# A change to a kernel

A Trainium2 kernel in raw Bass. Each change is traced through the code before it is run; then its result is given, and at the end why.

## The inputs

From the reference program:

~~~python
D_MODEL = 1024
BATCH = 1
SEQ = 512
DEPTH = 2
N_EVEN = (DEPTH + 1) // 2
N_ODD = DEPTH // 2
GDN_HEAD_DIM = 128
GDN_WIDTH = D_MODEL // 2
GDN_HEADS = GDN_WIDTH // GDN_HEAD_DIM
CONV_K = 4
CHUNK = 64
S5_WIDTH = D_MODEL - GDN_WIDTH
S5_GROUP = 16
S5_GROUPS = S5_WIDTH // S5_GROUP
S5_STATE = 64
SB_HEAD_DIM = 128
SB_HEADS = D_MODEL // SB_HEAD_DIM
QBLOCK = 128
FFN_HIDDEN = -(-8 * D_MODEL // (3 * 256)) * 256
EVEN_IN = 4 * GDN_WIDTH + 2 * GDN_HEADS + S5_WIDTH
NORM_EPS = 1e-6
kernel_name = "hybrid_gdn_s5_stickbreak_adaln"
~~~

The reference program's inputs, by name, type and shape:

~~~text
x: float32 [1, 512, 1024]
c: float32 [1, 1024]
ada_w: float32 [2, 1024, 6144]
ada_b: float32 [2, 6144]
norm_mix_w: float32 [2, 1024]
norm_ffn_w: float32 [2, 1024]
ffn_w_in: float32 [2, 1024, 5632]
ffn_w_out: float32 [2, 2816, 1024]
hy_w_in: float32 [1, 1024, 2568]
hy_conv_w: float32 [1, 4, 1536]
hy_a_log: float32 [1, 4]
hy_dt_bias: float32 [1, 4]
hy_head_norm_w: float32 [1, 128]
s5_lam_re: float32 [1, 32, 64]
s5_lam_im: float32 [1, 32, 64]
s5_log_dt: float32 [1, 32]
s5_b_re: float32 [1, 32, 64, 16]
s5_b_im: float32 [1, 32, 64, 16]
s5_c_re: float32 [1, 32, 16, 64]
s5_c_im: float32 [1, 32, 16, 64]
s5_d: float32 [1, 512]
s5_glu_w: float32 [1, 512, 512]
s5_glu_b: float32 [1, 512]
hy_w_out: float32 [1, 1024, 1024]
sb_w_in: float32 [1, 1024, 3072]
sb_w_out: float32 [1, 1024, 1024]
final_norm_w: float32 [1024]
~~~

## The kernel

This version passes the check below. Parts that the changes do not touch are left out, as marked.

~~~python
from contextlib import ExitStack
import numpy as np
import concourse.bass as bass
from concourse import mybir
F32 = mybir.dt.float32
F32R = mybir.dt.float32r
I32 = mybir.dt.int32
ALU = mybir.AluOpType
ACT = mybir.ActivationFunctionType
AX = mybir.AxisListType
P = 128
T = 512
D = 1024
KT = D // P
# ... lines 15 to 17 left out
NH = 4
# ... lines 19 to 26 left out
B_U, B_QKV, B_Z, B_GLU, B_OUT0, B_FF0 = 0, 4, 16, 20, 24, 32
FF_UNITS = 2 * (HALVES[0] + HALVES[1]) + 2 * 16
B_SB = B_FF0 + FF_UNITS
# ... lines 30 to 50 left out
def trunk(nc, x, c, ada_w, ada_b, norm_mix_w, norm_ffn_w, ffn_w_in, ffn_w_out, hy_w_in, hy_conv_w,
# ... lines 52 to 55 left out
    with ctx:
        base = -(-nc.sbuf_base // 64) * 64
        def at(name, offset, shape, dt=F32):
            return nc.alloc_sbuf_tensor_at(name, shape, dt, offset=base + round(offset * KB))
# ... lines 60 to 63 left out
        hn_hi = at("hn_hi", 64, [P, KT, T], F32R)
        hn_lo = at("hn_lo", 80, [P, KT, T], F32R)
        ff_hi = at("ff_hi", 96, [P, 12, T], F32R)
        ff_lo = at("ff_lo", 120, [P, 12, T], F32R)
        ada1_in = [at(f"ada1_in{s}", 144 + 12 * s, [P, 3072]) for s in range(2)]
        ada1_acc = at("ada1_acc", 168, [P, 3072])
# ... lines 70 to 86 left out
        m_pair, u_pair = (t[:, :, :].rearrange("p (i two) m -> p i two m", two=2) for t in (m_in, u_rows))
# ... lines 88 to 94 left out
        pw_re, pw_im = (at(n, 176.25 + 0.5625 * i, [P, SC + 1, PAIRS])
                        for i, n in enumerate(("pw_re", "pw_im")))
        f_co = at("f_co", 177.375, [P, 2, PAIRS])
        y_s5 = at("y_s5", 162, [P, 4, SC, NC])
# ... lines 99 to 104 stand in the diff
            return at(name, offset, [P, NH, TT, P])
        cq, ck, cv = (conv[:, w_, :, :].rearrange("p h (c i) -> p h c i", c=TT) for w_ in range(3))
# ... lines 107 to 122 left out
        out_tok = at("out_tok", 64, [P, TT, D])
# ... lines 124 to 128 left out
        ident, ones, triu, tril, below = (small(n, [P, P])
# ... lines 130 to 133 left out
        S = at("S", 194.5, [P, NH, P])
# ... lines 135 to 166 left out
        CONV, NMIX, NFFN, NFIN, GLUB, HNW = 0, 48, 64, 80, 88, 92
        banks = ctx.enter_context(nc.psum_tensor("banks", [P, 8, T], F32))
        bank = [banks[:, i, :] for i in range(8)]
# ... lines 170 to 172 left out
        def sem(name):
            return ctx.enter_context(nc.semaphore(name))
        raw_in = [sem(f"raw{s}_loaded") for s in range(2)]
        hi_done, lo_done = sem("weights_hi_done"), sem("weights_lo_done")
        block_done, block_free = sem("block_done"), sem("block_free")
# ... lines 178 to 183 left out
        xn_tok, xn_t, xn_done = sem("x_normed"), sem("x_normed_turned"), sem("x_normed_copied")
        ada0_ld = [sem(f"ada0_loaded{s}") for s in range(2)]
# ... lines 186 to 191 stand in the diff
        sq_done, sq_added, ss_done = sem("squares_ready"), sem("squares_added"), sem("mean_square_ready")
        sd_done, diag_done, rb_done = sem("norm_root_ready"), sem("norm_diag_ready"), sem("norm_rows_ready")
# ... lines 194 to 210 left out
        g_done, gc_sum, gc_diff, gates = (sem(n) for n in (
# ... lines 212 to 223 left out
        o_done, o_sq_done, o_root, on_done, mo_hi_done, mo_done = (sem(n) for n in (
# ... lines 225 to 262 left out
        def _(sp):
            def load_slot(n, s, views, first=False):
                if not first:
                    sp.wait_ge(lo_done, n - 1)
                for dst, src in views:
                    sp.dma_start(dst, src).then_inc(raw_in[s], 16)
            def cols(wt, col, k=KT, width=256):
                def views(s):
                    half = k // 2
                    dst = raw[s][:, 0:k * width].rearrange("p (k m) -> p k m", k=k)
                    src = wt[:, bass.ds(col, width)].rearrange("(k p) m -> p k m", p=P)
                    return [(dst[:, 0:half, :], src[:, 0:half, :]), (dst[:, half:k, :], src[:, half:k, :])]
                return views
            def ada0_tile(part, t):
                n = 8 * part + t
                if n >= 18:
                    sp.wait_ge(ada_used, n - 1)
                src = ada_w[0].rearrange("(p t) n -> p t n", t=8)[:, t, part * D:(part + 1) * D]
                sp.dma_start(ada0_in[n % 2][:, :], src).then_inc(ada0_ld[n % 2], 16)
            x_rows = x[0].rearrange("(t p) d -> p t d", p=P)
            for t in range(TT):
                sp.dma_start(x_tok[:, t, :], x_rows[:, t, :]).then_inc(x_in, 16)
            w = hy_w_in[0]
            U0 = 4 * W + 2 * NH
            for g in range(8):
                rows = ada_w[0].rearrange("(p t) n -> p t n", t=8)[:, 2 * (g % 4):2 * (g % 4) + 2, :]
                sp.dma_start(ada_first[g // 2][:, 2 * (g % 2):2 * (g % 2) + 2, :],
                             rows[:, :, (g // 4) * D:(g // 4 + 1) * D]).then_inc(first_ld[g], 16)
# ... lines 291 to 295 left out
            sp.wait_ge(hn_done, KT)
            sp.dma_start(skip[:, :, :].rearrange("p g h -> p (g h)"), s5_d.to_broadcast([GH, W]))\
              .then_inc(skip_in, 16)
            for t in range(4):
                sp.wait_ge(block_free, B_U + t + 1)
# ... lines 301 to 303 left out
            sp.wait_ge(u_out, 64)
# ... lines 305 to 307 left out
            for n in range(5, 8):
                load_slot(n, n % 2, cols(w, 256 * (n - 2))(n % 2))
            sp.wait_ge(v_done, 1)
            for t in range(8):
                ada0_tile(2, t)
                if t % 4 == 3:
                    load_slot(8 + t // 4, t // 4, cols(w, 256 * (6 + t // 4))(t // 4))
            for t in range(2):
                ada0_tile(3, t)
            for t in range(2, 7):
                ada0_tile(3, t)
            sp.wait_ge(k_done, 8)
            sp.wait_ge(skip_done, 1)
            for j in range(1, SC):
                sp.dma_start(m_in[j * GH:(j + 1) * GH, :, j * GH:P],
                             m_in[0:GH, :, 0:P - j * GH]).then_inc(m_done, 16)
            ada0_tile(3, 7)
            for s in range(2):
# ... lines 326 to 350 stand in the diff
                    def in_slots(i):
                        for s in range(2):
                            sp.wait_ge(lo_done, slot + 2 * i + s - 1)
                            dst = raw[s][:, :].rearrange("p (k two m) -> p k two m", k=KT, two=2)
                            for two in range(2):
                                src = ffn_w_in[layer][:, bass.ds(two * F + (first + s) * P + i * 256, P)]
                                sp.dma_start(dst[:, :, two, :], src.rearrange("(k p) m -> p k m", p=P))\
                                  .then_inc(raw_in[s], 16)
                    with sp.Fori(0, n_f // 2) as i:
                        in_slots(i)
                    slot += n_f
                    rows = ffn_w_out[layer][first * P:(first + n_f) * P, :]
                    with sp.Fori(0, 2) as i:
                        for s in range(4):
                            load_slot(slot + 4 * i + s, s % 2,
                                      cols(rows, 512 * i + 128 * s, k=n_f, width=P)(s % 2))
                    slot += 8
                    first += n_f
            ffn(0, 16)
            with sp.Fori(0, 2) as i:
                for pair in range(2):
                    for kind in range(3):
                        s = (3 * pair + kind) % 2
                        load_slot(54 + 6 * i + 3 * pair + kind, s,
                                  cols(sb_w_in[0], kind * D + 256 * pair + 512 * i)(s))
            early, late = sb_w_out[0][0:6 * P, :], sb_w_out[0][6 * P:8 * P, :]
            with sp.Fori(0, 2) as i:
                for s in range(2):
                    load_slot(66 + 2 * i + s, s, cols(early, 512 * i + 256 * s, k=6)(s))
            for s in range(2):
                load_slot(70 + s, s, cols(late, 512 * s, k=2, width=512)(s))
            ffn(1, 72)
            for t in range(TT):
                if t < 3:
                    sp.wait_ge(tok_dve, t + 1)
                else:
                    sp.wait_ge(tok_act, 1)
                sp.dma_start(out[0].rearrange("(t p) d -> p t d", p=P)[:, t, :],
                             out_tok[:, t, :]).then_inc(out_sem, 16)
            sp.wait_ge(out_sem, 16 * TT)
        @block.tensor
        def _(pe):
            def pass3(o, lh, ll, rh, rl, first, last):
# ... lines 394 to 400 stand in the diff
                for k in range(k_tiles):
                    if last_tile is not None and k == k_tiles - 1:
# ... lines 403 to 408 stand in the diff
            def four_blocks(slot, unit, rhs_hi, rhs_lo, k_tiles=KT, first=False):
                for s in range(2):
                    slot_ready(slot + s)
                    for j in range(2):
                        r = 2 * s + j
# ... lines 414 to 420 stand in the diff
                        pe.wait_ge(block_free, unit + two - 3)
                mh, ml = halves_of(whi[0]), halves_of(wlo[0])
                for k in range(KT):
                    pe.wait_ge(hn_done, 8 * n + k + 1)
                    for two in range(2):
                        last = pass3(bank[pair[two]][:, :], mh[:, k, two, :], ml[:, k, two, :], hn_hi[:, k, :],
# ... lines 427 to 439 stand in the diff
                for c_ in range(TT):
                    pe.matmul(bank[6][:, c_:c_ + 1], sq_sum[:, c_ * P:(c_ + 1) * P],
                              ones[:, 0:1], start=False, stop=False)
                pe.wait_ge(sq_done, 8 * n)
                for c_ in range(TT):
                    last = pe.matmul(bank[6][:, c_:c_ + 1], last_sq[:, c_ * P:(c_ + 1) * P],
                                     ones[:, 0:1], start=False, stop=c_ == TT - 1)
# ... lines 447 to 460 stand in the diff
                    for k in range(KT):
                        m = 8 * (part + n) + k
                        last = pe.matmul(bank[b][:, m:m + 1], acc[:, k * P:(k + 1) * P], ones[:, 0:1],
                                         start=True, stop=True)
                last.then_inc(mod_sum, 1)
# ... lines 466 to 470 left out
            def shift_tile(t):
                pe.wait_ge(first_ld[t // 2], 16)
                if t == 0:
                    pe.wait_ge(c_ready, 1)
                    pe.wait_ge(sq_zero, 1)
                    pe.matmul(bank[4][:, 0:KT], ones[:, :], sq_sum[:, 0:KT], start=True, stop=False)
# ... lines 477 to 506 left out
            pe.wait_ge(ada_used, 8)
# ... lines 508 to 538 left out
            def w_turned(first, n):
                pe.wait_ge(wt_done, 2)
                pe.wait_ge(ba_copied, 1)
                for q in range(first, first + n):
# ... lines 543 to 546 left out
                        pe.wait_ge(w_done, q - 2)
                    for r in range(4):
                        i = 4 * (q % 4) + r
# ... lines 550 to 562 stand in the diff
            pe.wait_ge(w_done, 8)
            pe.wait_ge(g_abs, 1)
            pe.wait_ge(u_in, 16 * SC)
            for part in range(2):
                for hb in range(2):
                    b = 4 + 2 * part + hb
                    for r in range(8):
                        for par in range(2):
                            i = 8 * hb + r
                            last = pe.matmul(bank[b][64 * par:64 * par + 64, r * NC:(r + 1) * NC],
                                             w_in[2 * part + hb][:, r, 64 * par:64 * par + 64],
                                             u_rows[:, 2 * i + par, :], start=True, stop=True)
                    last.then_inc(p_sum, 1)
            def squares_summed(w_, heads):
                for hd in heads:
                    pe.wait_ge(qk_sq, NH * w_ + hd + 1)
                    for c_ in range(TT):
                        last = pe.matmul(bank[6 - w_][:, TT * hd + c_:TT * hd + c_ + 1],
                                         tmp_o[hd % 2][:, c_ * P:(c_ + 1) * P], ones[:, 0:1],
                                         start=True, stop=True)
                    last.then_inc(qk_sum, 1)
            def taps():
# ... lines 585 to 589 left out
                pe.wait_ge(block_free, B_QKV + 6)
                for r in range(4):
                    for q, b in enumerate(TAP_BANKS):
                        pe.matmul(bank[b][0:48, r * P:(r + 1) * P], both_re[:, 4 * q + r, :],
                                  v_re[:, 4 * q + r, 0:SC, :], start=True, stop=False)
                    for q, b in enumerate(TAP_BANKS):
# ... lines 596 to 599 left out
            def gate_sums():
# ... lines 601 to 604 left out
                pe.matmul(bank[7][:, 356:372], ones[:, :], gl, start=True, stop=True).then_inc(gc_sum, 1)
            def after_third():
                squares_summed(1, (0, 1))
                gate_sums()
            blocks_then(4, B_QKV + 4, {2: lambda: squares_summed(0, (0, 1))})
# ... lines 610 to 620 stand in the diff
                    pe.wait_ge(drained[q % 4], q // 4)
                for c_ in range(n):
# ... lines 623 to 630 left out
            pe.wait_ge(mod_done, 2)
# ... lines 632 to 675 left out
                mul("d2t", hd, Da, DaT)
            for hd in range(NH):
# ... lines 678 to 683 stand in the diff
                mul("d4t", hd, Db, DbT)
            for hd in range(NH):
                wait_drained(pe, "d4t", hd)
                wait_drained(pe, "x1", hd)
                mul("x2", hd, DaT, X)
# ... lines 689 to 696 stand in the diff
                mul("x3", hd, DbT, X)
            pe.wait_ge(ys_done, 1)
            pe.wait_ge(mod_done, 3)
            four_blocks(10, B_GLU, ys_hi, ys_lo, k_tiles=4)
# ... lines 701 to 732 left out
            for c_ in range(TT):
                for hd in range(NH):
                    if c_ == 0:
# ... lines 736 to 740 left out
                        pe.wait_ge(block_free, B_OUT0)
# ... lines 742 to 747 left out
                for hd in range(NH):
# ... lines 749 to 752 left out
                    if c_ == TT - 1:
                        last.then_inc(o_done, 1)
# ... lines 755 to 770 left out
            for r in range(4):
                if r == 2:
# ... lines 773 to 777 left out
                    slot_ready(13)
# ... lines 779 to 783 left out
            for r in range(4, 8):
                if r % 2 == 0:
                    slot_ready(12 + r // 2)
                mixed(r, s5_half + gdn_half).then_inc(block_done, 1)
            norm(1)
            def to_tokens(k):
                pe.wait_ge(h_scaled, 8 * 4 + k + 1)
                if k >= 2:
                    pe.wait_ge(fin_copied, k - 1)
                for t in range(TT):
# ... lines 794 to 802 stand in the diff
                            pe.wait_ge(block_free, unit + 4 * i + r - 3)
                            mh = whi[s][:, :].rearrange("p (k two m) -> p k two m", k=KT, two=2)
                            ml = wlo[s][:, :].rearrange("p (k two m) -> p k two m", k=KT, two=2)
# ... lines 806 to 816 stand in the diff
                    else:
                        with pe.Fori(0, n_f // 2) as i:
# ... lines 819 to 827 stand in the diff
                            slot_ready(slot + m)
                            pe.wait_ge(block_free, unit + 2 * m - 3)
                            gemm(s, s % 2, 0, ff_hi, ff_lo, n_f, P, units=2,
                                 last_tile=unit if m == 0 else None)
# ... lines 832 to 838 stand in the diff
                            gemm(s, s % 2, 0, ff_hi, ff_lo, n_f, P, units=2,
# ... lines 840 to 846 stand in the diff
                s, unit = (p_ + kind) % 2, B_SB + 6 * p_ + m
                if j == 0:
                    slot_ready(54 + 3 * p_ + kind)
                pe.wait_ge(block_free, unit - 1)
                mh = whi[s][:, :].rearrange("p (k m) -> p k m", k=KT)
                ml = wlo[s][:, :].rearrange("p (k m) -> p k m", k=KT)
                if kind < 2:
                    for k in range(KT):
                        last = pass3(bank[7 - j][:, :], mh[:, k, j * P:(j + 1) * P],
                                     ml[:, k, j * P:(j + 1) * P], hn_hi[:, k, :], hn_lo[:, k, :],
                                     k == 0, k == KT - 1)
                else:
                    for tt in range(2):
                        t0 = (2 * j + tt) * P
                        for k in range(KT):
                            last = pass3(bank[7 - j][:, tt * 256:(tt + 1) * 256],
                                         hn_hi[:, k, t0:t0 + P], hn_lo[:, k, t0:t0 + P],
# ... lines 864 to 867 left out
            def scores(hd):
                if hd % 2 == 0:
                    pe.wait_ge(block_free, B_SB + 3 * hd + 6)
# ... lines 871 to 903 left out
            def first_heads(m, ks=range(6)):
# ... lines 905 to 907 left out
                if 0 in ks:
                    pe.wait_ge(block_free, B_OUT1 + m - 1)
                mh = whi[s][:, 0:1536].rearrange("p (k m) -> p k m", k=6)
                ml = wlo[s][:, 0:1536].rearrange("p (k m) -> p k m", k=6)
                for k in ks:
                    last = pass3(bank[7 - j][:, :], mh[:, k, j * P:(j + 1) * P],
                                 ml[:, k, j * P:(j + 1) * P], ff_hi[:, k, :], ff_lo[:, k, :],
# ... lines 915 to 917 left out
            def last_heads(m):
                s = m // 4
                if m % 4 == 0:
                    slot_ready(70 + s)
# ... lines 922 to 924 left out
                for k in range(2):
                    last = pass3(bank[b][:, :], mh[:, k, c_], ml[:, k, c_], ff_hi[:, 6 + k, :],
                                 ff_lo[:, 6 + k, :], m < 6 and k == 0, k == 1)
                if m % 2 == 0:
# ... lines 929 to 936 stand in the diff
                a, b = 2 * p_, 2 * p_ + 1
                project(p_ + 1, 0)
# ... lines 939 to 982 left out
        def _(act):
# ... lines 984 to 1030 left out
            act.activation(rstd[:, :], ss[:, :], ACT.Sqrt, bias=EPS_C, scale=1.0 / D).then_inc(sd_done, 1)
# ... lines 1032 to 1048 left out
            def hi(n, s, width=2048, first=False):
# ... lines 1050 to 1052 left out
                act.activation(whi[s][:, 0:width], raw[s][:, 0:width], ACT.Copy).then_inc(hi_done, 1)
            def hi_at(n0, i, per, s, width=2048):
                act.wait_ge(raw_in[s], 32 * (n0 // 2 + 1) + 16 * per * i)
                act.wait_ge(block_done, 2 * (n0 - 1) + 2 * per * i)
                act.activation(whi[s][:, 0:width], raw[s][:, 0:width], ACT.Copy).then_inc(hi_done, 1)
# ... lines 1058 to 1064 left out
            def norm(n, shift):
                norm_root(n)
                norm_hi(n, shift)
            def square(value, n, m, i=None):
                at_ = m if i is None else m + 4 * i
                act.wait_ge(block_free, value)
# ... lines 1071 to 1081 left out
            for r in range(4):
                act.wait_ge(block_done, B_U + r + 1)
                act.activation(u_perm[:, r, :, :], perm(bank[r]), ACT.Copy).then_inc(block_free, 1)
# ... lines 1085 to 1088 left out
            def squares(n):
                hd, w_ = n % NH, n // NH
# ... lines 1091 to 1093 left out
                act.activation(tmp_o[hd % 2][:, :], conv[:, w_, hd, :], ACT.Square).then_inc(qk_sq, 1)
            def qkv(i):
# ... lines 1096 to 1101 left out
                def silu(r):
                    act.wait_ge(block_free, B_QKV + 4 * i + r + 1)
# ... lines 1104 to 1152 left out
            act.wait_ge(gc_diff, 1)
# ... lines 1154 to 1177 left out
            for r in range(4):
                act.wait_ge(block_done, B_Z + 4)
                act.activation(z_act[:, r, :], bank[r], ACT.Silu).then_inc(block_free, 1)
# ... lines 1181 to 1198 left out
            for r in range(4):
# ... lines 1200 to 1202 left out
                act.activation(tmp[r % 2][:, :], bank[r], ACT.Sigmoid,
                               bias=vb[:, GLUB + r:GLUB + r + 1]).then_inc(block_free, 1)
# ... lines 1205 to 1214 left out
            for hd in range(NH):
                act.wait_ge(o_done, hd + 1)
# ... lines 1217 to 1231 left out
            def ffn(layer, slot, unit, n):
                act.preload_act_table(ACT.Silu)
                hidden = FT * layer
                for half, n_f in enumerate(HALVES):
                    with act.Fori(0, n_f // 2) as i:
                        for s in range(2):
                            m = hidden + 2 * i + s
                            act.wait_ge(block_done, unit + 4 * i + 2 * s + 1)
# ... lines 1240 to 1244 left out
                    slot, unit, hidden = slot + n_f, unit + 2 * n_f, hidden + n_f
# ... lines 1246 to 1262 left out
                    slot, unit = slot + 8, unit + 16
# ... lines 1264 to 1269 left out
            def projected(p_, m):
# ... lines 1271 to 1273 left out
                if kind < 2:
                    act.activation(sb_qk[:, kind, n + j, :], bank[b], ACT.Copy,
                                   scale=float(P) ** -0.5 if kind == 0 else 1.0).then_inc(block_free, 1)
                else:
                    act.activation(sb_v[:, 2 * j:2 * j + 2, n:n + 2, :],
                                   bank[7 - j].rearrange("p (t h d) -> p t h d", t=2, h=2), ACT.Copy)\
                       .then_inc(block_free, 1)
# ... lines 1281 to 1301 left out
            def out_hi(hd):
                act.wait_ge(sb_o, hd + 1)
                act.activation(ff_hi[:, hd, :], bank[hd % 2], ACT.Copy).then_inc(sbo_hi, 1)
# ... lines 1305 to 1344 left out
            for m in range(KT):
                if m < 2:
                    act.wait_ge(out_added, m + 1)
                else:
                    act.wait_ge(block_free, B_OUT1 + 6 + m - 1)
# ... lines 1350 to 1358 left out
            act.activation(rstd[:, :], ss[:, :], ACT.Sqrt, bias=EPS_C, scale=1.0 / D).then_inc(sd_done, 1)
# ... lines 1360 to 1362 left out
        def _(dve):
# ... lines 1364 to 1401 left out
            def ada0_tile(part, t):
                n = 8 * part + t
                acc = ada0_acc[part % 2]
                if n == 6:
                    dve.wait_ge(c_ready, 1)
                if t == 0 and part % 2 == 0 and part > 0:
                    dve.wait_ge(mod_sum, part // 2)
# ... lines 1409 to 1414 stand in the diff
                if t == 0 or n == 6:
                    TS(acc[:, :], src, c_act[:, t:t + 1], None, MUL).then_inc(ada_used, 7 if n == 6 else 1)
                else:
                    dve.wait_ge(ada_used, n)
                    STT(acc[:, :], src, c_act[:, t:t + 1], acc[:, :], MUL, ADD)\
                        .then_inc(ada_used, 1)
# ... lines 1421 to 1427 stand in the diff
                TTO(sq_sum[:, :], sq_sum[:, :], sq[:, :], ADD).then_inc(sq_added, 1)
            def lo(n, s, width=2048):
                dve.wait_ge(hi_done, n + 1)
                TTO(wlo[s][:, 0:width], raw[s][:, 0:width], whi[s][:, 0:width].bitcast(F32), SUB)\
                    .then_inc(lo_done, 1)
            def lo_half(n, half):
                dve.wait_ge(hi_done, n + 1)
                s, c_ = n % 2, slice(1024 * half, 1024 * half + 1024)
                return TTO(wlo[s][:, c_], raw[s][:, c_], whi[s][:, c_].bitcast(F32), SUB)
            def norm_diag(n):
                dve.wait_ge(sd_done, n + 1)
                step(dve.reciprocal(rstd[:, :], rstd[:, :]))
# ... lines 1440 to 1446 stand in the diff
                    lo_half(slot, 0)
                dve.wait_ge(rb_done, n)
                def scaled(k):
# ... lines 1450 to 1453 left out
                def rest(k):
                    dve.wait_ge(hi_norm, 8 * n + k + 1)
                    STT(hn_lo[:, k, :], tmp[k % 2][:, :], mod[:, shift + k:shift + k + 1],
                        hn_hi[:, k, :].bitcast(F32), ADD, SUB).then_inc(hn_done, 1)
# ... lines 1458 to 1463 left out
                if slot is not None:
                    lo_half(slot, 1).then_inc(lo_done, 1)
            def norm(n, scale_w, shift, slot=None):
                norm_diag(n)
                norm_apply(n, scale_w, shift, slot)
# ... lines 1469 to 1531 left out
            dve.wait_ge(mod_sum, 1)
            TTO(mod[:, 0:8], bank[4][:, 0:KT], ada_bias[:, 0:8], ADD)
            TTO(mod[:, 8:16], bank[7][:, 8:16], ada_bias[:, 8:16], ADD).then_inc(mod_done, 1)
            dve.wait_ge(mod_done, 1)
            step(STT(n_scale[:, :], mod[:, 8:16], 1.0, vb[:, NMIX:NMIX + 8], ADD, MUL))
            dve.wait_ge(xn_done, KT)
            for k in range(KT):
# ... lines 1539 to 1544 left out
                TTO(hn_lo[:, k, :], tmp[k % 2][:, :], hn_hi[:, k, :].bitcast(F32), SUB).then_inc(hn_done, 1)
# ... lines 1546 to 1582 left out
            def conv_block(i, r):
                dve.wait_ge(conv_tap, 4 * i + r + 1)
                for s in range(1, 4):
                    w_ = CONV + 12 * (3 - s) + 4 * i + r
# ... lines 1587 to 1590 left out
                last.then_inc(block_free, 1)
# ... lines 1592 to 1643 left out
            for r in range(1, 4):
                for t in range(2):
                    ada0_tile(3, 2 * (r - 1) + t)
# ... lines 1647 to 1649 left out
            dve.tensor_copy(s_fac[:, :, :], bank[7][:, 356:372].rearrange("p (c n) -> p c n", c=TT))
            TTO(k_fac[:, :, :], bank[7][:, 356:372].rearrange("p (c n) -> p c n", c=TT), gc[:, :, :], SUB)\
# ... lines 1652 to 1658 stand in the diff
            step(TS(k_root[:, :, :].rearrange("p h c -> p (h c)"), bank[5][:, 0:16], EPS, None, ADD))
            step(dve.reciprocal(k_gain[:, :, :], k_root[:, :, :]))
# ... lines 1661 to 1666 stand in the diff
                q, b, _ = gp(name, hd)
                dve.wait_ge(gdn_done, q + 1)
# ... lines 1669 to 1679 left out
            for t in range(2, 4):
                ada0_tile(4, t)
# ... lines 1682 to 1692 left out
            for t in range(4, 6):
                ada0_tile(4, t)
# ... lines 1695 to 1699 left out
            for t in range(6, 8):
                ada0_tile(4, t)
# ... lines 1702 to 1709 left out
                    .then_inc(x0_done, 1)
            def onto(name, dst, op):
# ... lines 1712 to 1731 stand in the diff
            onto("x3", X, ADD)
            for r in range(4):
                dve.wait_ge(block_free, B_GLU + r + 1)
# ... lines 1735 to 1791 left out
            def residual(value, b, gate, m, units=1):
                dve.wait_ge(block_done, value)
                STT(h[:, m, :], bank[b], mod[:, bass.ds(gate + m, 1)], h[:, m, :], MUL, ADD)\
                    .then_inc(block_free, units)
            def residual_blocks(unit, slot, n, gate, banks_of):
                for m in range(KT):
                    residual(unit + m + 1, banks_of[m], gate, m)
                    if m < KT - 1:
# ... lines 1800 to 1805 stand in the diff
                hidden = FT * layer
# ... lines 1807 to 1813 stand in the diff
                            m = hidden + 2 * i + s
                            dve.wait_ge(block_done, unit + 4 * i + 2 * s + 2)
                            dve.wait_ge(gate_act, m + 1)
                            dve.wait_ge(block_free, unit + 4 * i + 2 * s)
# ... lines 1818 to 1820 left out
                            TTO(ff_lo[:, 2 * i + s, :], tmp[1][:, :], ff_hi[:, 2 * i + s, :].bitcast(F32), SUB)\
                                .then_inc(block_free, 2)
                            if with_ada:
                                dve.wait_ge(ada1_ld[s], 64 * half + 16 * i)
                                dve.wait_ge(ada_used, 46 + 8 * half + s + 2 * i)
                                STT(ada1_acc[:, :], ada1_in[s][:, :], c_act[:, bass.ds(i * 2 + (s - 2), 1)],
                                    ada1_acc[:, :], MUL, ADD).then_inc(ada_used, 1)
# ... lines 1828 to 1834 stand in the diff
                            for s in range(4):
                                residual(unit + 8 * i + 2 * s + 2, s, gate, 4 * i + s, units=2)
                                lo(slot + 2 + s + 4 * i, s % 2, n_f * P if s < 2 else 2048)
                    else:
                        for m in range(KT):
                            residual(unit + 2 * m + 2, m % 4, gate, m, units=2)
                            if final:
                                if m >= 2:
                                    dve.wait_ge(fin_t, m - 1)
                                dve.wait_ge(block_free, unit + 2 * m + 2)
# ... lines 1845 to 1848 left out
                            if m < 6 or (layer == 0 and m == 6):
                                lo(slot + 2 + m, m % 2, n_f * P if m < 6 else 2048)
# ... lines 1851 to 1857 stand in the diff
                    dve.wait_ge(sb_lo, hd)
                STT(e_b[:, :], zb[hd % 2][:, :], -1.0, zb[hd % 2][:, :], MUL, MIN).then_inc(sb_abs, 1)
                if between is not None:
                    between()
# ... lines 1862 to 1871 left out
            def out_lo(hd):
                dve.wait_ge(sbo_hi, hd + 1)
                TTO(ff_lo[:, hd, :], bank[hd % 2], ff_hi[:, hd, :].bitcast(F32), SUB).then_inc(sbo_done, 1)
# ... lines 1875 to 1919 left out
            for m in range(KT):
# ... lines 1921 to 1929 left out
                else:
                    last.then_inc(block_free, 1)
# ... lines 1932 to 1947 left out
        def _(pool):
# ... lines 1949 to 1988 left out
            for part, src in enumerate((s5_c_re, s5_c_im)):
                rows = src[0].rearrange("(q g) h p -> (g h) q p", q=4)
                for two in range(2):
                    pool.dma_start(c_raw[:, part, :, 64 * two:64 * two + 64], rows).then_inc(c_raw_in, 16)
# ... lines 1993 to 2061 left out
            for hd in range(NH):
                pool.wait_ge(qd_done, hd + 1)
                wait_drained(pool, "kt", hd)
                pool.tensor_tensor(kd_tok[:, hd, :, :], k_tok[:, hd, :, :], bc(k_fac[:, :, hd], P), MUL)\
                    .then_inc(kd_done, 1)
# ... lines 2067 to 2072 stand in the diff
                        pool.wait_ge(ada_used, 45 + 8 * half + s + 2 * i)
                        pool.wait_ge(block_done, B_FF0)
                        src = ada_w[1].rearrange("(p t) n -> p (t n)", t=8)[
                            :, bass.ds(i * (2 * 6 * D) + (s - 2) * 6 * D + half * 3 * D, 3 * D)]
                        pool.dma_start(ada1_in[s][:, :], src).then_inc(ada1_ld[s], 16)
_INS = ["x", "c", "ada_w", "ada_b", "norm_mix_w", "norm_ffn_w", "ffn_w_in", "ffn_w_out", "hy_w_in",
        "hy_conv_w", "hy_a_log", "hy_dt_bias", "hy_head_norm_w", "s5_lam_re", "s5_lam_im",
        "s5_log_dt", "s5_b_re", "s5_b_im", "s5_c_re", "s5_c_im", "s5_d", "s5_glu_w", "s5_glu_b",
        "hy_w_out", "sb_w_in", "sb_w_out", "final_norm_w"]
# ... lines 2082 to 2095 left out
~~~

## The check

Each version is built for the chip and then run in the instruction-level simulator with its race detector on. The run must end, and the outputs must be finite and agree with the reference within bounds. A version can fail by a data race, a semaphore race, a deadlock, NaN or inf, wrong values, a read of memory that it has not written, or a refusal by the build. The simulator fills memory that was never written with NaN and refuses most reads of bytes that still belong to an earlier tile. The race detector takes semaphore waits and drains, with what follows from them, as order. Queue order serves between TensorE's matmuls and transposes, except in the row-tile case below; on another engine it does not order a compute instruction's write after an earlier compute instruction's read, whatever the distance. It also counts as data races, when nothing orders them, two engines on one PSUM bank and 32-partition quadrant, reads included; two matmuls from different row tiles of one tiling mode into one bank and quadrant; and two Pool instructions in which different Q7 cores both read or both write the same 16 partitions, the cores being counted from each operand's start partition. A wait on an engine's compute instruction covers its earlier compute instructions. Most reads of SBUF or PSUM bytes last written under another tensor's name are refused, padding included.

## Change 1, to the kernel above

~~~diff
--- before.py
+++ after.py
@@ -99,6 +99,8 @@
         ys_hi, ys_lo = at("ys_hi", 154, [P, 4, T], F32R), at("ys_lo", 182, [P, 4, T], F32R)
         ada0_in = [at(f"ada0_in{s}", 178 + 4 * s, [P, 1024]) for s in range(2)]
         ada0_acc = [at("ada0_acc0", 186, [P, 1024]), at("ada0_acc1", 194.5, [P, 1024])]
+        gate_in = [at(f"gate_in{s}", o, [P, 4, D]) for s, o in enumerate((96, 138))]
+        gate_acc = at("gate_acc", 112, [P, 1024])
         conv = at("conv", 96, [P, 3, NH, T])
         z_act = at("z_act", 170, [P, NH, T])
         def gdn(name, offset):
@@ -186,6 +188,7 @@
         first_ld = [sem(f"ada_first{g}_loaded") for g in range(8)]
         ba_rows, ba_copied = sem("ba_rows_summed"), sem("ba_rows_copied")
         ada1_ld = [sem(f"ada1_loaded{s}") for s in range(2)]
+        gate_ld = [sem(f"ada_gate{s}_loaded") for s in range(2)]
         both_done = sem("both_groups_ready")
         sq_zero, shift_sum = sem("square_sums_zeroed"), sem("shift_columns_summed")
         ada_used, mod_sum, mod_done = sem("ada_tiles_used"), sem("mod_summed"), sem("mod_ready")
@@ -326,25 +329,24 @@
                 load_slot(10 + s, s, cols(s5_glu_w[0], 256 * s, k=4)(s))
             for t in range(8):
                 ada0_tile(4, t)
-            for t in range(2):
-                ada0_tile(5, t)
             for i in range(SC):
                 if i == 0:
                     for q in range(4):
                         wait_drained(sp, "y", q)
                 sp.dma_start(y_dram[i].rearrange("(g h) c -> h g c", h=GH),
                              u_rows[i * GH:(i + 1) * GH, :, :]).then_inc(y_out, 16)
-            for t in range(2, 4):
-                ada0_tile(5, t)
             sp.wait_ge(y_out, 128)
             for t in range(4):
                 sp.dma_start(y_s5[:, t, :, :],
                              y_dram[:, t * P:(t + 1) * P, :].rearrange("i p c -> p i c")).then_inc(y_in, 16)
-            for t in range(4, 8):
-                ada0_tile(5, t)
-            with sp.Fori(0, 2) as i:
-                for s in range(2):
-                    load_slot(12 + 2 * i + s, s, cols(hy_w_out[0], 512 * i + 256 * s)(s))
+            for s in range(2):
+                load_slot(12 + s, s, cols(hy_w_out[0], 256 * s)(s))
+            sp.wait_ge(o_done, NH)
+            for s in range(2):
+                sp.dma_start(gate_in[s][:, :, :], ada_w[0].rearrange("(p t) n -> p t n", t=8)[
+                    :, 4 * s:4 * s + 4, 5 * D:6 * D]).then_inc(gate_ld[s], 16)
+            for s in range(2):
+                load_slot(14 + s, s, cols(hy_w_out[0], 512 + 256 * s)(s))
             def ffn(layer, slot):
                 first = 0
                 for half, n_f in enumerate(HALVES):
@@ -394,7 +396,10 @@
                 pe.matmul(o, lh, rh, start=first, stop=False)
                 pe.matmul(o, lh, rl, start=False, stop=False)
                 return pe.matmul(o, ll, rh, start=False, stop=last)
-            def gemm(b, s, j, rhs_hi, rhs_lo, k_tiles=KT, width=256, units=1, last_tile=None):
+            def mod_column(b, part, k, acc):
+                return pe.matmul(bank[b][:, 8 * part + k:8 * part + k + 1], acc[:, k * P:(k + 1) * P],
+                                 ones[:, 0:1], start=True, stop=True)
+            def gemm(b, s, j, rhs_hi, rhs_lo, k_tiles=KT, width=256, units=1, last_tile=None, between=None):
                 mh = whi[s][:, 0:k_tiles * width].rearrange("p (k m) -> p k m", k=k_tiles)
                 ml = wlo[s][:, 0:k_tiles * width].rearrange("p (k m) -> p k m", k=k_tiles)
                 c0, c1 = j * P, (j + 1) * P
@@ -403,6 +408,8 @@
                         pe.wait_ge(block_free, last_tile)
                     last = pass3(bank[b][:, :], mh[:, k, c0:c1], ml[:, k, c0:c1],
                                  rhs_hi[:, k, :], rhs_lo[:, k, :], k == 0, k == k_tiles - 1)
+                    if between is not None and k < k_tiles - 1:
+                        between(k)
                 last.then_inc(block_done, units)
             def slot_ready(n):
                 pe.wait_ge(lo_done, n + 1)
@@ -414,7 +421,7 @@
                         if not first:
                             pe.wait_ge(block_free, unit + r - 3)
                         gemm(r, s, j, rhs_hi, rhs_lo, k_tiles)
-            def as_tiles_come(slot, unit, n, pair, halves_of):
+            def as_tiles_come(slot, unit, n, pair, halves_of, between=None):
                 slot_ready(slot)
                 if unit > 0:
                     for two in range(2):
@@ -427,13 +434,9 @@
                                      hn_lo[:, k, :], k == 0, k == KT - 1)
                         if k == KT - 1:
                             last.then_inc(block_done, 1)
+                    if between is not None and k < KT - 1:
+                        between(k)
             def norm(n, mods=()):
-                def mod_columns(part):
-                    for k in range(KT):
-                        last = pe.matmul(bank[3][:, 8 * part + k:8 * part + k + 1],
-                                         ada1_acc[:, (part % 3) * D + k * P:(part % 3) * D + (k + 1) * P],
-                                         ones[:, 0:1], start=True, stop=True)
-                    return last
                 last_sq = sq_two[1] if n == 3 else sq
                 pe.wait_ge(sq_added, 8 * n + 7)
                 pe.matmul(bank[6][:, 0:TT], ones[:, :], bd_lower[:, 15:15 + 16 * TT:16], start=True, stop=False)
@@ -447,14 +450,12 @@
                 last.then_inc(ss_done, 1)
                 if mods:
                     pe.wait_ge(ada_used, 64)
-                    mod_columns(mods[0])
+                for part in mods:
+                    for k in range(KT):
+                        mod_column(3, part, k, ada1_acc[:, (part % 3) * D:(part % 3 + 1) * D])
                 pe.wait_ge(diag_done, n + 1)
                 pe.matmul(bank[6][:, :], ones[:, :], diag[:, :, :].rearrange("p c i -> p (c i)"),
                           start=True, stop=True).then_inc(rb_done, 1)
-                for part in mods[1:]:
-                    last = mod_columns(part)
-                if mods:
-                    last.then_inc(mod_sum, 1)
             def mod_parts(part, accs, n_used, b=7):
                 for n, acc in enumerate(accs):
                     pe.wait_ge(ada_used, n_used[n])
@@ -550,13 +551,13 @@
                         last = pe.transpose(bank[W_BANKS[q % 3]][:, r * P:(r + 1) * P],
                                             src[:, i, :, :].rearrange("p j h -> p (j h)"), ident[:, :])
                     last.then_inc(wt_t_done, 1)
-            def blocks_then(slot, unit, then):
+            def blocks_then(slot, unit, then, inside=None):
                 for s in range(2):
                     slot_ready(slot + s)
                     for j in range(2):
                         r = 2 * s + j
                         pe.wait_ge(block_free, unit + r - 3)
-                        gemm(r, s, j, hn_hi, hn_lo)
+                        gemm(r, s, j, hn_hi, hn_lo, between=inside if r == 3 else None)
                         if r in then:
                             then[r]()
             blocks_then(2, B_QKV, {0: lambda: w_turned(0, 3), 1: after_second, 2: lambda: w_turned(6, 2)})
@@ -610,11 +611,17 @@
             taps()
             pe.wait_ge(k_done, 2)
             blocks_then(6, B_QKV + 8, {0: lambda: squares_summed(0, (2, 3)), 2: after_third})
-            def third_and_fourth_parts():
-                pe.wait_ge(gc_diff, 1)
-                mod_parts(2, ada0_acc, (24, 32))
-            blocks_then(8, B_Z, {0: lambda: squares_summed(1, (2, 3)),
-                                 2: third_and_fourth_parts})
+            def third_and_fourth_parts(k):
+                if 1 <= k < 5:
+                    half, part = (k - 1) % 2, 2 + (k - 1) // 2
+                    if half == 0:
+                        pe.wait_ge(gc_diff, 1)
+                        pe.wait_ge(ada_used, 8 * part + 8)
+                    for m in range(4 * half, 4 * half + 4):
+                        last = mod_column(7, part, m, ada0_acc[part % 2])
+                    if k == 4:
+                        last.then_inc(mod_sum, 1)
+            blocks_then(8, B_Z, {0: lambda: squares_summed(1, (2, 3))}, third_and_fourth_parts)
             def product(name, hd, f, n=TT):
                 q, b, _ = gp(name, hd)
                 if q >= 4:
@@ -678,6 +685,12 @@
                 wait_drained(pe, "d2t", hd)
                 pe.wait_ge(x0_done, hd + 1)
                 mul("x1", hd, DbT, X)
+                if hd == 0:
+                    pe.wait_ge(block_free, B_Z + 4)
+                    pe.wait_ge(ada_used, 40)
+                for k in range(2 * hd, 2 * hd + 2):
+                    last = mod_column(3, 4, k, ada0_acc[0])
+            last.then_inc(mod_sum, 1)
             for hd in range(NH):
                 wait_drained(pe, "d2", hd)
                 mul("d4", hd, DbT, Db)
@@ -689,8 +702,6 @@
             for hd in range(NH):
                 wait_drained(pe, "d4", hd)
                 mul("d8t", hd, Da, DaT)
-            pe.wait_ge(block_free, B_Z + 4)
-            mod_parts(4, ada0_acc, (40, 48), 3)
             for hd in range(NH):
                 wait_drained(pe, "d8t", hd)
                 wait_drained(pe, "x2", hd)
@@ -794,9 +805,25 @@
                     last = pe.transpose(bank[4 + k % 2][:, t * P:(t + 1) * P],
                                         tmp[k % 2][:, t * P:(t + 1) * P], ident[:, :])
                 last.then_inc(fin_t, 1)
+            def gate_part(k):
+                if k == 1:
+                    pe.wait_ge(ada_used, 48)
+                last = mod_column(7, 5, k, gate_acc)
+                if k == KT - 2:
+                    mod_column(7, 5, k + 1, gate_acc).then_inc(mod_sum, 1)
+            def late_last(k):
+                if k < 2:
+                    late_parts(22)(k)
+            def late_parts(first):
+                def column(k):
+                    n = first + k
+                    last = mod_column(7, 6 + n // 8, n % 8, ada1_acc[:, (n // 8) * D:(n // 8 + 1) * D])
+                    if n == 23:
+                        last.then_inc(mod_sum, 1)
+                return column
             def ffn(layer, slot, unit, n):
                 for half, n_f in enumerate(HALVES):
-                    def hidden_blocks(i, s):
+                    def hidden_blocks(i, s, between=None):
                         slot_ready(slot + 2 * i + s)
                         for two in range(2):
                             r = 2 * s + two
@@ -806,11 +833,13 @@
                             for k in range(KT):
                                 last = pass3(bank[r][:, :], mh[:, k, two, :], ml[:, k, two, :],
                                              hn_hi[:, k, :], hn_lo[:, k, :], k == 0, k == KT - 1)
+                                if between is not None and two == 1 and k < KT - 1:
+                                    between(k)
                             last.then_inc(block_done, 1)
                     if half == 0:
                         as_tiles_come(slot, unit, n, (0, 1),
                                       lambda w_: w_[:, :].rearrange("p (k two m) -> p k two m", k=KT, two=2))
-                        hidden_blocks(0, 1)
+                        hidden_blocks(0, 1, gate_part if layer == 0 else None)
                         with pe.Fori(1, n_f // 2) as i:
                             for s in range(2):
                                 hidden_blocks(i, s)
@@ -819,9 +848,6 @@
                             for s in range(2):
                                 hidden_blocks(i, s)
                     slot, unit = slot + n_f, unit + 2 * n_f
-                    if layer == 0 and half == 0:
-                        mod_parts(6 + 3 * half, [ada1_acc[:, r * D:(r + 1) * D] for r in range(3)],
-                                  [56 + 8 * half] * 3)
                     if layer == 1 and half == 1:
                         for m in range(KT):
                             s = m % 4
@@ -832,7 +858,20 @@
                             if m > 0:
                                 to_tokens(m - 1)
                         return
-                    with pe.Fori(0, 2) as i:
+                    first = 0
+                    if layer == 0 and half == 0:
+                        for m in range(3):
+                            slot_ready(slot + m)
+                            pe.wait_ge(block_free, unit + 2 * m - 3)
+                            if m == 0:
+                                pe.wait_ge(ada_used, 56)
+                            gemm(m, m % 2, 0, ff_hi, ff_lo, n_f, P, units=2, last_tile=unit if m == 0 else None,
+                                 between=late_parts(11 * m) if m < 2 else late_last)
+                        slot_ready(slot + 3)
+                        pe.wait_ge(block_free, unit + 3)
+                        gemm(3, 1, 0, ff_hi, ff_lo, n_f, P, units=2)
+                        first = 1
+                    with pe.Fori(first, 2) as i:
                         for s in range(4):
                             slot_ready(slot + 4 * i + s)
                             pe.wait_ge(block_free, unit + 8 * i + 2 * s - 3)
@@ -840,7 +879,7 @@
                                  last_tile=unit if s == 0 else None)
                     slot, unit = slot + 8, unit + 16
             ffn(0, 16, B_FF0, 1)
-            norm(2, mods=(9, 10, 11))
+            norm(2, mods=(9, 10))
             pe.wait_ge(cons_r, 1)
             def project(p_, m):
                 kind, j = m // 2, m % 2
@@ -929,8 +968,13 @@
                     last.then_inc(out_done, 1)
                 else:
                     last.then_inc(block_done, 1)
+            def last_part(k):
+                for m in ((k,) if k < KT - 2 else (k, k + 1)):
+                    last = mod_column(3, 11, m, ada1_acc[:, 2 * D:3 * D])
+                if k == KT - 2:
+                    last.then_inc(mod_sum, 1)
             as_tiles_come(54, B_SB, 2, (7, 5),
-                          lambda w_: w_[:, :].rearrange("p (k two m) -> p k two m", k=KT, two=2))
+                          lambda w_: w_[:, :].rearrange("p (k two m) -> p k two m", k=KT, two=2), last_part)
             for m in range(2, 6):
                 project(0, m)
             for p_ in range(3):
@@ -1409,6 +1453,9 @@
                 if n < 16:
                     dve.wait_ge(first_ld[n // 2], 16)
                     src = ada_first[n // 4][:, n % 4, :]
+                elif part == 5:
+                    dve.wait_ge(gate_ld[t // 4], 16)
+                    src, acc = gate_in[t // 4][:, t % 4, :], gate_acc
                 else:
                     dve.wait_ge(ada0_ld[n % 2], 16 * (n // 2 - 7))
                     src = ada0_in[n % 2][:, :]
@@ -1421,7 +1468,7 @@
             def mod_parts(n, part, parts=2):
                 dve.wait_ge(mod_sum, n + 1)
                 c_ = slice(8 * part, 8 * (part + parts))
-                b = 3 if n in (2, 4) else 7
+                b = 3 if n in (2, 5) else 7
                 TTO(mod[:, c_], bank[b][:, c_], ada_bias[:, c_], ADD).then_inc(mod_done, 1)
             def add_square(n, k):
                 dve.wait_ge(sq_done if n else x_done, (8 * (n - 1) + k + 1) if n else k + 1)
@@ -1440,7 +1487,7 @@
                 TTO(diag[:, :, :], ident[:, :].unsqueeze(1).to_broadcast([P, TT, P]), bc(rstd[:, :], P), MUL)\
                     .then_inc(diag_done, 1)
             def norm_apply(n, scale_w, shift, slot=None):
-                dve.wait_ge(mod_done, (1, 3, 4, 5)[n])
+                dve.wait_ge(mod_done, (1, 3, 5, 6)[n])
                 step(STT(n_scale[:, :], mod[:, shift + 8:shift + 16], 1.0, vb[:, scale_w:scale_w + 8],
                          ADD, MUL))
                 if slot is not None:
@@ -1652,7 +1699,6 @@
                 .then_inc(gc_diff, 1)
             for t in range(6, 8):
                 ada0_tile(3, t)
-            mod_parts(1, 2)
             dve.wait_ge(qk_sum, 2 * NH)
             TS(q_eps[:, :, :].rearrange("p h c -> p (h c)"), bank[6][:, 0:16], EPS, P * EPS, ADD, MUL)\
                 .then_inc(q_cols, 1)
@@ -1661,6 +1707,7 @@
             dve.wait_ge(beta_done, 1)
             step(TTO(k_gain[:, :, :], k_gain[:, :, :], beta[:, :, :].rearrange("p c h -> p h c"), MUL))
             TS(k_minus[:, :, :], k_gain[:, :, :], -1.0, None, MUL).then_inc(k_cols, 1)
+            mod_parts(1, 2)
             for t in range(2):
                 ada0_tile(4, t)
             def product(name, hd):
@@ -1712,20 +1759,12 @@
                 for hd in range(NH):
                     src, free = product(name, hd)
                     TTO(dst[:, hd, :, :], dst[:, hd, :, :], src, op).then_inc(free, 1)
-            for t in range(2):
-                ada0_tile(5, t)
             onto("x1", X, ADD)
-            for t in range(2, 4):
-                ada0_tile(5, t)
+            mod_parts(2, 4, 1)
             for hd in range(NH):
                 src, free = product("d4t", hd)
                 dve.tensor_copy(DaT[:, hd, :, :], src).then_inc(free, 1)
-            for t in range(4, 6):
-                ada0_tile(5, t)
             onto("x2", X, ADD)
-            for t in range(6, 8):
-                ada0_tile(5, t)
-            mod_parts(2, 4)
             dve.wait_ge(ys_hi_done, 1)
             TTO(ys_lo[:, :, :], y_s5[:, :, :, :].rearrange("p k j c -> p k (j c)"),
                 ys_hi[:, :, :].bitcast(F32), SUB).then_inc(ys_done, 1)
@@ -1800,6 +1839,9 @@
                         add_square(n, m)
                     if m % 2 and m < KT - 1:
                         lo(slot + 2 + m // 2, (m // 2) % 2)
+                    if m < 4:
+                        for t in range(2 * m, 2 * m + 2):
+                            ada0_tile(5, t)
             residual_blocks(B_OUT0, 12, 1, 16, (4, 5, 6, 7, 0, 1, 2, 3))
             norm(1, NFFN, 24, 17)
             def ffn(layer, slot, unit, n, gate):
@@ -1807,7 +1849,7 @@
                 for half, n_f in enumerate(HALVES):
                     if layer == 0:
                         if half == 1:
-                            dve.wait_ge(mod_sum, 4)
+                            dve.wait_ge(mod_sum, 5)
                         step(dve.memset(ada1_acc[:, :], 0.0))
                     def hidden_tiles(i, with_ada):
                         for s in range(2):
@@ -1828,7 +1870,8 @@
                     ada_steps(dve, layer, n_f, hidden_tiles)
                     slot, unit, hidden = slot + n_f, unit + 2 * n_f, hidden + n_f
                     if layer == 0 and half == 0:
-                        mod_parts(3, 6, 3)
+                        mod_parts(3, 5, 1)
+                        mod_parts(4, 6, 3)
                     final = layer == 1 and half == 1
                     if half == 0:
                         with dve.Fori(0, 2) as i:
@@ -1851,7 +1894,7 @@
                     slot, unit = slot + 8, unit + 16
             ffn(0, 16, B_FF0, 1, 40)
             norm(2, NMIX + 8, 48, 55)
-            mod_parts(4, 9, 3)
+            mod_parts(5, 9, 3)
             def scores(hd, between=None):
                 dve.wait_ge(sbz_done, hd + 1)
                 if hd > 0:
@@ -2067,6 +2110,7 @@
                 pool.wait_ge(kd_done, hd + 1)
                 pool.tensor_tensor(rk_tok[:, hd, :, :], k_tok[:, hd, :, :], bc(gc_exp[:, :, hd], P), MUL)\
                     .then_inc(rk_done, 1)
+            pool.wait_ge(ada_used, 48)
             for half in range(2):
                 with pool.Fori(1, 5) as i:
                     for s in range(2):
~~~

### Trace

1. Hunks in order.
- Hunk 1: new `gate_in` at 96 and 138 KB (16 KB each) and `gate_acc` at 112 KB (4 KB).
- Hunk 2: new semaphores `gate_ld`.
- Hunk 3 (SP): part 5 no longer streams through `ada0_in`. Two `gate_in` loads go after `o_done >= NH`, between slots 12-13 and 14-15.
- Hunks 4-8 (PE helpers): `mod_column`, `between` callbacks in `gemm` and `as_tiles_come`, `norm` mods without a `mod_sum` increment.
- Hunks 9-12 (PE): parts 2-3 inside block 3 of `blocks_then(8, ...)` in bank 7; part 4 inside the `x1` loop in bank 3.
- Hunks 13-18 (PE): `gate_part` (part 5, bank 7) in `hidden_blocks(0, 1)`; `late_parts`/`late_last` (parts 6-8, bank 7) in the first three output blocks of layer 0, half 0; part 11 in `last_part`, bank 3.
- DVE hunks: part 5 tiles move into `residual_blocks`; `mod_parts` is renumbered; `mod_done` waits become (1, 3, 5, 6); the half-1 memset waits for `mod_sum` 5.
- Pool hunk: `wait_ge(ada_used, 48)` before the `ada1_in` loads.

2. Numbering of `mod_sum`. PE increments are: 1 for parts 0-1, 2 in `third_and_fourth_parts` at k = 4, 3 after the `x1` loop, 4 in `gate_part` at k = 6, 5 in the late column n = 23, 6 in `last_part` at k = 6. DVE waits n + 1: `mod_parts(1, 2)` for 2, `(2, 4, 1)` for 3, `(3, 5, 1)` for 4, `(4, 6, 3)` for 5, `(5, 9, 3)` for 6. The banks also match: `b = 3 if n in (2, 5) else 7`. `norm_apply` n = 1 needs part 4 (`mod_done` 3), n = 2 needs parts 6-7 (5), n = 3 needs part 10 (6). The numbers agree.

3. Parts 2-3: k = 1, 2 give part 2 columns 0-3 and 4-7; k = 3, 4 give part 3. The waits are `ada_used` 24 and 32, and DVE runs `ada0_tile(3, 6..7)` before it moves `mod_parts(1, 2)`. `qk_sum` is produced in block 0 of the same PE group, earlier. No cycle here.

4. Part 4: hd = 0..3 gives columns 0..7, after `block_free >= B_Z + 4` and `ada_used >= 40`. `ys_lo` at 182-190 KB covers `ada0_acc0` at 186-190; DVE writes `ys_lo` after `mod_parts(2, 4, 1)` waited for the PE reads. Closed.

5. Does `gate_part(0)` read `gate_acc` before its wait, which stands only at k = 1? `as_tiles_come` first waits `hn_done >= 8 * n + k + 1` with n = 1. That DVE work follows `residual_blocks`, where tiles 40..47 are computed at m = 0..3. A wait on an engine's compute instruction covers its earlier compute instructions, so k = 0 is ordered. The same chain covers the DVE read of bank 7 at m = 3. Columns 0..6, then 7, are complete.

6. Space under `gate_acc`, 112-116 KB, is `ff_hi` tiles 8 and 9 (96 + 2m). Those belong to i = 4, whose `block_done` comes after `hidden_blocks(0, 1)` on PE. `gate_in[1]` reaches 154 KB and meets `ada1_in0` at 144; Pool now waits `ada_used` 48, after the last read. What holds 96-112 and 138-154 KB at the load depends on lines left out; `o_done >= NH` guards it as far as printed.

7. Late columns. `FFN_HIDDEN` = 11 * 256 = 2816, or 22 tiles; `ff_hi` holds 12, so the first half is at most 12, and `11 * m` fits n_f = 12. Then m = 0 gives n = 0..10 (k = 0..10), m = 1 gives n = 11..21, and m = 2 gives n = 22, 23 at k = 0, 1. So `mod_sum` reaches 5 only inside the gemm of m = 2.

8. What must hold before PE enters that gemm? With n_f = 12, after `unit + 2 * n_f`, unit = 32 + 24 = 56 and slot = 16 + 12 = 28.
- m = 0: `slot_ready(28)`, `block_free >= 53`, last tile at 56.
- m = 1: `slot_ready(29)`, `block_free >= 55`.
- m = 2: `slot_ready(30)` is `lo_done >= 31`, then `pe.wait_ge(block_free, unit + 2 * m - 3)` is `block_free >= 57`.

9. Does `block_free` pass 56 without a residual? B_OUT0 = 24 plus eight residuals gives 32. Each hidden tile ends with `.then_inc(block_free, 2)`, after `wait_ge(block_free, unit + 4 * i + 2 * s)`, so twelve tiles give 56. The line `dve.wait_ge(block_free, unit + 2 * m + 2)` after a residual of 2 units confirms the exact count. So 57 needs `residual(unit + 2, 0, ..., units=2)` of i = 0, s = 0, which makes 58.

10. When does DVE issue that residual? Its order after the hidden tiles is `mod_parts(3, 5, 1)`, `mod_parts(4, 6, 3)`, then `with dve.Fori(0, 2)` with the residuals. `mod_parts(4, 6, 3)` executes `dve.wait_ge(mod_sum, 5)`. By step 7, PE gives the fifth increment inside gemm m = 2, behind `block_free >= 57`. PE waits for DVE and DVE waits for PE.

11. Could the slot wait break or repeat the circle? `lo(slot + 2 + s + 4 * i, ...)` for slot 30 is also issued by DVE after the first residual, in the same loop. `lo_done >= 31` is therefore unreachable as well, so PE stops already at `slot_ready(30)`. The old code did all of parts 6-8 before the first output block, so `mod_parts(3, 6, 3)` before the residuals met no such wait. The cycle does not depend on timing: both engines run their streams in program order and no other printed increment supplies either count.

12. A second suspicion: `mod[:, 40:48]` is written by `mod_parts(3, 5, 1)`, and the first residual reads `mod` at gate 40 after only waits on `mod_sum` and `block_done`, neither of which follows from that write. The Trainium skill's Vector engine page says the DRAIN alone does not make a same-engine read after write safe, though one intervening operation removed the staleness it measured, and a TTO stands between. This could be reported as a race, but the residual is never reached.

13. Layer 1's part 11: `last_part` k = 0..6 gives columns 0..7 in bank 3, after norm 2's wait for `ada_used` 64. It would come later than the stop.

14. Ranking: the circle at the third output block of layer 0, half 0 is certain on every schedule. The possible read-after-write race lies behind it. The forecast is a deadlock: PE at slot 30 / `block_free` 57, DVE at `mod_sum` 5.

Verdict before the run: it deadlocks (chance of passing: 3 in 100).

### Result

The version failed with a data race.

~~~text
PsumBankConflict: PSUM bank conflict (core 0): DVE READ(banks) and the earlier PE WRITE(banks) both use PSUM bank 7, partitions 0-31, and nothing orders them: the earlier instruction is PE instruction #2262 and engine DVE is only synchronized with PE instructions through #2234.
Prior Instruction I-3237 :  PE Matmult out=[dt.float32@banks_set+3638:[[4096, 128], [1, 1]]] in=[dt.float32@ones_147_set:[[128, 128], [1, 1]], dt.float32@ada1_acc_62_set+768:[[3072, 128], [1, 128]]] start_tensor_calc=True stop_tensor_calc=True tile_size=(128, 128) tile_position=(0, 0) 
Current Instruction I-8224 : DVE TensorTensor wait:S[mod_summed]>=4 out=[dt.float32@mod_167_set+40:[[96, 128], [1, 8]]] in=[dt.float32@banks_set+3624:[[4096, 128], [1, 8]], dt.float32@ada_bias_166_set+40:[[96, 128], [1, 8]]] op=AluOpType.add  update:S[mod_ready]++1
~~~

## Trying a fix

The DVE instruction is `mod_parts(3, 5, 1)`: it waits for `mod_summed` 4 and reads offset 3624, bank 7 column 40. The PE instruction writes 3638, column 54, from `ada1_acc` + 768, so it is `late_parts` n = 6. `gate_part` gave the fourth count earlier, and nothing holds the later columns off bank 7 until DVE has read. The change set this off by splitting the read while both column groups share bank 7. Steps 8 to 11 hold too: columns 22 and 23 lie behind the first residual, which DVE issues after waiting for `mod_sum` 5. A repair must finish all 24 columns in output blocks 0 and 1 and read parts 5 to 8 once, after the fifth count. The residual then needs a wait for the new `mod[:, 40:48]`. A spare bank alone would leave the circle.

~~~diff
--- before.py
+++ after.py
@@ -812,13 +812,10 @@
                 if k == KT - 2:
                     mod_column(7, 5, k + 1, gate_acc).then_inc(mod_sum, 1)
-            def late_last(k):
-                if k < 2:
-                    late_parts(22)(k)
             def late_parts(first):
                 def column(k):
-                    n = first + k
-                    last = mod_column(7, 6 + n // 8, n % 8, ada1_acc[:, (n // 8) * D:(n // 8 + 1) * D])
-                    if n == 23:
-                        last.then_inc(mod_sum, 1)
+                    for n in ((first + k,) if k < 10 else (first + k, first + k + 1)):
+                        last = mod_column(7, 6 + n // 8, n % 8, ada1_acc[:, (n // 8) * D:(n // 8 + 1) * D])
+                        if n == 23:
+                            last.then_inc(mod_sum, 1)
                 return column
             def ffn(layer, slot, unit, n):
@@ -867,5 +864,5 @@
                                 pe.wait_ge(ada_used, 56)
                             gemm(m, m % 2, 0, ff_hi, ff_lo, n_f, P, units=2, last_tile=unit if m == 0 else None,
-                                 between=late_parts(11 * m) if m < 2 else late_last)
+                                 between=late_parts(12 * m) if m < 2 else None)
                         slot_ready(slot + 3)
                         pe.wait_ge(block_free, unit + 3)
@@ -1488,5 +1485,5 @@
                     .then_inc(diag_done, 1)
             def norm_apply(n, scale_w, shift, slot=None):
-                dve.wait_ge(mod_done, (1, 3, 5, 6)[n])
+                dve.wait_ge(mod_done, (1, 3, 4, 5)[n])
                 step(STT(n_scale[:, :], mod[:, shift + 8:shift + 16], 1.0, vb[:, scale_w:scale_w + 8],
                          ADD, MUL))
@@ -1871,6 +1868,6 @@
                     slot, unit, hidden = slot + n_f, unit + 2 * n_f, hidden + n_f
                     if layer == 0 and half == 0:
-                        mod_parts(3, 5, 1)
-                        mod_parts(4, 6, 3)
+                        mod_parts(4, 5, 4)
+                        dve.wait_ge(mod_done, 4)
                     final = layer == 1 and half == 1
                     if half == 0:
~~~

Blocks 0 and 1 have eleven gaps each; two columns in the last gap give 12 + 12, so `mod_sum` 5 comes before any wait for a residual. DVE then reads bank 7 after every write, and `mod_done` ends at 5 with matching waits. Block 1 needs `lo_done` 30 before the residual; slots 28 and 29 are likely split in the hidden tiles, on left-out lines. The remaining risk is part 11 and the reused space at 96 to 154 KB. Chance of passing: 77 in 100.

The patched version passed the check.

The run confirms that the patched version passes; it was not run on a chip. The patch cures the fault and keeps the interleaving: one read of bank 7 now follows columns 40 to 71. "A repair must finish all 24 columns in output blocks 0 and 1" is too strong: a separate bank, with the parts 6-8 read after the residual loop, would also remove both the bank conflict and the circle (not run). The forecast's `lo` for slots 28 and 29 guessed at left-out lines. No hunk was run alone.

## Why change 1 failed

The check's rule for one PSUM bank and 32-partition quadrant decides: two engines need an order between them, disjoint columns or not. PE's waits in the first output block are on `ada_used` 56, the slot and `block_free`, at most 56; none follows from the DVE read.

Before the change, part 5 was read together with part 4 from bank 3, and after parts 2-3 bank 7 was next read for the mod columns only when parts 6-8 were complete.

By the Trainium skill's PSUM page a TensorE write and a VectorE read that overlap in one bank and quadrant raise `PSUM_COLLISION` and can return wrong data, so a chip is harmed whenever they overlap (not run).

The trace in hindsight. The gap is at step 7. Its counts are right, but it never asked who still had to read bank 7 while n = 0..10 were written in m = 0, though step 1 had placed both `gate_part` and `late_parts` there. Step 5 said "The same chain covers the DVE read of bank 7 at m = 3"; that concerns an earlier read, and no step tested `mod_parts(3, 5, 1)` against later PE writes. Setting that line after `ada_steps(...)` beside the `between=late_parts(11 * m)` would have shown it.

The circle of steps 8-11 holds in the printed code. It was only ranked wrongly, since the bank conflict comes in m = 0, before it. The patched version lacks it: `late_parts(12 * m)` ends with n = 23 in m = 1, which needs `block_free` only up to 55, and 56 in the m = 0 block before it, both supplied by the hidden tiles. Step 12's missing wait on `mod` was likely also a race (not run); the patched version adds `dve.wait_ge(mod_done, 4)`.

To carry over. When small matmul columns are moved between other matmuls, list for their PSUM bank and quadrants every read or write by another engine that may be outstanding at that point, other columns included, and find the wait that orders each one before or after the matmuls. A deadlock found further on does not finish that check.
